# Rebalancing the mixer loop: the fold of the S5 output matrices is split between GpSimd and ScalarE, the value copy moves, and projection matmuls are respread

A Trainium2 kernel in raw Bass, reviewed for correctness before it was run.

## The reference

~~~python
import math
import jax, jax.numpy as jnp
from jax import lax
import numpy as np
D_MODEL = 1024
BATCH = 1
SEQ = 256
DEPTH = 2
ATTN_WIDTH = D_MODEL // 2
HEAD_DIM = 64
N_ATTN_HEADS = ATTN_WIDTH // HEAD_DIM
DILATED_PATTERNS = ((128, 1), (512, 4), (2048, 16))
REL_BUCKETS = 32
REL_MAX_DISTANCE = 1024
SSM_WIDTH = D_MODEL - ATTN_WIDTH
SSM_GROUP = 16
SSM_GROUPS = SSM_WIDTH // SSM_GROUP
SSM_STATE = 64
STEP_MIN = 1e-3
STEP_MAX = 1e-1
PEER_HEADS = 8
PEER_KEYS = 128
PEER_EXPERTS = PEER_KEYS * PEER_KEYS
PEER_QUERY_DIM = 128
PEER_TOPK = 16
PEER_CHUNK = 128
EPS = 1e-6
NEG_INF = -1e30
kernel_name = "hybrid_dilated_attn_s5_peer_encoder"
def _rmsnorm(x, g):
    x32 = x.astype(jnp.float32)
    y = x32 * lax.rsqrt(jnp.mean(x32 * x32, axis=-1, keepdims=True) + EPS) * g.astype(jnp.float32)
    return y.astype(x.dtype)
def _t5_buckets(rel):
    half = REL_BUCKETS // 2
    max_exact = half // 2
    n = np.abs(rel)
    large = max_exact + (np.log(np.maximum(n, 1) / max_exact)
                         / np.log(REL_MAX_DISTANCE / max_exact) * (half - max_exact)).astype(np.int32)
    large = np.minimum(large, half - 1)
    return (np.where(rel > 0, half, 0) + np.where(n < max_exact, n, large)).astype(np.int32)
def _band_structure(length, dilation, half):
    blk = half
    nb = -(-length // blk)
    ql = np.arange(blk)[:, None]
    t = np.arange(3 * blk)[None, :]
    delta = t - blk - ql
    key_pos = (np.arange(nb)[:, None, None] - 1) * blk + t[None]
    valid = (np.abs(delta)[None] <= half) & (key_pos >= 0) & (key_pos < length)
    buckets = _t5_buckets(delta * dilation)
    return nb, valid, buckets
def _dilated_band_attention(q, k, v, rel_bias, window, dilation):
    bsz, seq, heads, hd = q.shape
    half = window // (2 * dilation)
    blk = half
    length = seq // dilation
    nb, valid, buckets = _band_structure(length, dilation, half)
    pad = nb * blk - length
    def to_sub(t):
        return t.reshape(bsz, length, dilation, heads, hd).transpose(0, 2, 3, 1, 4)
    qs = jnp.pad(to_sub(q), ((0, 0), (0, 0), (0, 0), (0, pad), (0, 0)))
    qs = qs.reshape(bsz, dilation, heads, nb, blk, hd)
    def windows(t):
        tp = jnp.pad(to_sub(t), ((0, 0), (0, 0), (0, 0), (blk, pad + blk), (0, 0)))
        tp = tp.reshape(bsz, dilation, heads, nb + 2, blk, hd)
        return jnp.concatenate([tp[:, :, :, :-2], tp[:, :, :, 1:-1], tp[:, :, :, 2:]], axis=4)
    kw, vw = windows(k), windows(v)
    bias = jnp.transpose(rel_bias[buckets], (2, 0, 1)).astype(jnp.float32)
    logits = jnp.einsum('brhnqd,brhnkd->brhnqk', qs, kw,
                        preferred_element_type=jnp.float32) * (hd ** -0.5)
    logits = jnp.where(valid[None, None, None], logits + bias[None, None, :, None], NEG_INF)
    m = jnp.max(logits, axis=-1, keepdims=True)
    p = jnp.exp(logits - m)
    s = jnp.sum(p, axis=-1, keepdims=True)
    o = jnp.einsum('brhnqk,brhnkd->brhnqd', p, vw.astype(jnp.float32)) / s
    lse = (m + jnp.log(s))[..., 0]
    o = o.reshape(bsz, dilation, heads, nb * blk, hd)[:, :, :, :length]
    o = o.transpose(0, 3, 1, 2, 4).reshape(bsz, seq, heads, hd)
    lse = lse.reshape(bsz, dilation, heads, nb * blk)[:, :, :, :length]
    lse = lse.transpose(0, 3, 1, 2).reshape(bsz, seq, heads)
    return o, lse
def _dilated_attention_mixture(q, k, v, rel_bias):
    outs, lses = zip(*[_dilated_band_attention(q, k, v, rel_bias, w, d) for w, d in DILATED_PATTERNS])
    weights = jax.nn.softmax(jnp.stack(lses), axis=0)
    return jnp.sum(weights[..., None] * jnp.stack(outs), axis=0)
def _ssm_combine(e_i, e_j):
    a_i, b_i = e_i
    a_j, b_j = e_j
    return a_j * a_i, a_j * b_i + b_j
def _s5_bidirectional(u, lam_re, lam_im, log_step, b_re, b_im, c_re, c_im, d_skip):
    bsz, seq, _ = u.shape
    f32 = jnp.float32
    u_g = u.astype(f32).reshape(bsz, seq, SSM_GROUPS, SSM_GROUP)
    lam = lax.complex(lam_re.astype(f32), lam_im.astype(f32))
    step = jnp.exp(log_step.astype(f32))[..., None]
    lam_bar = jnp.exp(lam * step)
    b = lax.complex(b_re.astype(f32), b_im.astype(f32))
    b_bar = ((lam_bar - 1.0) / lam)[..., None] * b
    c = lax.complex(c_re.astype(f32), c_im.astype(f32))
    u_c = u_g.astype(jnp.complex64)
    y = d_skip.astype(f32).reshape(SSM_GROUPS, SSM_GROUP) * u_g
    for direction, rev in ((0, False), (1, True)):
        bu = jnp.einsum('bsgc,gpc->bsgp', u_c, b_bar[direction])
        a = jnp.broadcast_to(lam_bar[direction], (1, seq, SSM_GROUPS, SSM_STATE))
        _, states = lax.associative_scan(_ssm_combine, (a, bu), axis=1, reverse=rev)
        y = y + jnp.einsum('bsgp,gcp->bsgc', states, c[direction]).real
    return y.reshape(bsz, seq, SSM_WIDTH)
def _peer(h, w_query, sub_keys, expert_u, expert_v):
    bsz, seq, dm = h.shape
    f32 = jnp.float32
    q = (h @ w_query).reshape(bsz, seq, PEER_HEADS, PEER_QUERY_DIM)
    half = PEER_QUERY_DIM // 2
    s1 = jnp.einsum('bshk,hnk->bshn', q[..., :half], sub_keys[0], preferred_element_type=f32)
    s2 = jnp.einsum('bshk,hnk->bshn', q[..., half:], sub_keys[1], preferred_element_type=f32)
    t1, i1 = lax.top_k(s1, PEER_TOPK)
    t2, i2 = lax.top_k(s2, PEER_TOPK)
    cand = (t1[..., :, None] + t2[..., None, :]).reshape(bsz, seq, PEER_HEADS, PEER_TOPK * PEER_TOPK)
    top_s, top_c = lax.top_k(cand, PEER_TOPK)
    e1 = jnp.take_along_axis(i1, top_c // PEER_TOPK, axis=-1)
    e2 = jnp.take_along_axis(i2, top_c % PEER_TOPK, axis=-1)
    experts = e1 * PEER_KEYS + e2
    gates = jax.nn.softmax(top_s, axis=-1)
    n_chunk = (bsz * seq) // PEER_CHUNK
    sel = PEER_HEADS * PEER_TOPK
    hc = h.reshape(n_chunk, PEER_CHUNK, dm)
    ec = experts.reshape(n_chunk, PEER_CHUNK, sel)
    gc = gates.reshape(n_chunk, PEER_CHUNK, sel)
    def chunk(args):
        h_c, e_c, g_c = args
        act = jax.nn.gelu(jnp.einsum('td,ted->te', h_c, expert_u[e_c], preferred_element_type=f32),
                          approximate=False)
        out = jnp.einsum('te,ted->td', g_c * act, expert_v[e_c].astype(f32))
        return out.astype(h.dtype)
    return lax.map(chunk, (hc, ec, gc)).reshape(bsz, seq, dm)
def setup_inputs(seed: int = 0) -> dict:
    key = jax.random.key(seed)
    ks = jax.random.split(key, 24)
    f32 = jnp.float32
    def nrm(k, shape, scale):
        return jax.random.normal(k, shape, f32) * scale
    mix_in = 3 * ATTN_WIDTH + SSM_WIDTH
    ssm_shape = (DEPTH, 2, SSM_GROUPS, SSM_STATE)
    return {
        "x": nrm(ks[0], (BATCH, SEQ, D_MODEL), 1.0),
        "w_in": nrm(ks[1], (DEPTH, D_MODEL, mix_in), D_MODEL ** -0.5),
        "w_out": nrm(ks[2], (DEPTH, D_MODEL, D_MODEL), D_MODEL ** -0.5),
        "rel_bias": nrm(ks[3], (REL_BUCKETS, N_ATTN_HEADS), 0.5),
        "g_attn": 1.0 + nrm(ks[4], (DEPTH, ATTN_WIDTH), 0.05),
        "g_ssm": 1.0 + nrm(ks[5], (DEPTH, SSM_WIDTH), 0.05),
        "norm_mix": 1.0 + nrm(ks[6], (DEPTH, D_MODEL), 0.05),
        "norm_ffn": 1.0 + nrm(ks[7], (DEPTH, D_MODEL), 0.05),
        "lam_re": -0.5 + nrm(ks[8], ssm_shape, 0.01),
        "lam_im": math.pi * jnp.arange(SSM_STATE, dtype=f32) + nrm(ks[9], ssm_shape, 0.01),
        "log_step": jax.random.uniform(ks[10], (DEPTH, 2, SSM_GROUPS), f32,
                                       minval=math.log(STEP_MIN), maxval=math.log(STEP_MAX)),
        "b_re": nrm(ks[11], (DEPTH, 2, SSM_GROUPS, SSM_STATE, SSM_GROUP), (2 * SSM_GROUP) ** -0.5),
        "b_im": nrm(ks[12], (DEPTH, 2, SSM_GROUPS, SSM_STATE, SSM_GROUP), (2 * SSM_GROUP) ** -0.5),
        "c_re": nrm(ks[13], (DEPTH, 2, SSM_GROUPS, SSM_GROUP, SSM_STATE), (2 * SSM_STATE) ** -0.5),
        "c_im": nrm(ks[14], (DEPTH, 2, SSM_GROUPS, SSM_GROUP, SSM_STATE), (2 * SSM_STATE) ** -0.5),
        "d_skip": nrm(ks[15], (DEPTH, SSM_WIDTH), 1.0),
        "w_glu": nrm(ks[16], (DEPTH, SSM_WIDTH, 2 * SSM_WIDTH), SSM_WIDTH ** -0.5),
        "w_query": nrm(ks[17], (DEPTH, D_MODEL, PEER_HEADS * PEER_QUERY_DIM), D_MODEL ** -0.5),
        "sub_keys": nrm(ks[18], (DEPTH, 2, PEER_HEADS, PEER_KEYS, PEER_QUERY_DIM // 2),
                         (PEER_QUERY_DIM // 2) ** -0.5),
        "expert_u": nrm(ks[19], (DEPTH, PEER_EXPERTS, D_MODEL), D_MODEL ** -0.5),
        "expert_v": nrm(ks[20], (DEPTH, PEER_EXPERTS, D_MODEL), PEER_HEADS ** -0.5),
        "norm_final": 1.0 + nrm(ks[21], (D_MODEL,), 0.05),
    }
def reference(x, w_in, w_out, rel_bias, g_attn, g_ssm, norm_mix, norm_ffn, lam_re, lam_im,
              log_step, b_re, b_im, c_re, c_im, d_skip, w_glu, w_query, sub_keys,
              expert_u, expert_v, norm_final):
    bsz, seq, _ = x.shape
    for l in range(DEPTH):
        h = _rmsnorm(x, norm_mix[l])
        proj = h @ w_in[l]
        q = proj[..., :ATTN_WIDTH].reshape(bsz, seq, N_ATTN_HEADS, HEAD_DIM)
        k = proj[..., ATTN_WIDTH:2 * ATTN_WIDTH].reshape(bsz, seq, N_ATTN_HEADS, HEAD_DIM)
        v = proj[..., 2 * ATTN_WIDTH:3 * ATTN_WIDTH].reshape(bsz, seq, N_ATTN_HEADS, HEAD_DIM)
        u = proj[..., 3 * ATTN_WIDTH:]
        attn = _dilated_attention_mixture(q, k, v, rel_bias)
        attn = attn.reshape(bsz, seq, ATTN_WIDTH).astype(x.dtype)
        y = jax.nn.gelu(_s5_bidirectional(u, lam_re[l], lam_im[l], log_step[l], b_re[l], b_im[l],
                                          c_re[l], c_im[l], d_skip[l]).astype(x.dtype),
                        approximate=False)
        ab = y @ w_glu[l]
        ssm = ab[..., :SSM_WIDTH] * jax.nn.sigmoid(ab[..., SSM_WIDTH:])
        mix = jnp.concatenate([_rmsnorm(attn, g_attn[l]), _rmsnorm(ssm, g_ssm[l])], axis=-1)
        x = x + mix @ w_out[l]
        x = x + _peer(_rmsnorm(x, norm_ffn[l]), w_query[l], sub_keys[l], expert_u[l], expert_v[l])
    return _rmsnorm(x, norm_final)
_drawn_inputs = setup_inputs
def setup_inputs(seed=0):
    import zlib
    import numpy as np
    out = dict(_drawn_inputs(seed))
    spreads = {}
    factors = {}
    for name, (base, spread) in spreads.items():
        noise = np.random.default_rng([zlib.crc32(name.encode()), seed]).standard_normal(out[name].shape)
        drawn = base * np.exp(spread * noise) if base else spread * noise
        out[name] = __import__('jax').numpy.asarray(drawn.astype(out[name].dtype))
    for name, factor in factors.items():
        out[name] = (out[name] * factor).astype(out[name].dtype)
    return out
~~~

## The kernel before

This version passed the check below.

Parts that the change does not touch are left out, as marked.

~~~python
import concourse.bass as bass
from concourse import mybir
from contextlib import ExitStack
F32 = mybir.dt.float32
F32R = mybir.dt.float32r
U32 = mybir.dt.uint32
ALU = mybir.AluOpType
ACT = mybir.ActivationFunctionType
AX = mybir.AxisListType
P = 128
D = 1024
S = 256
DEPTH = 2
AW = 512
HD = 64
NH = 8
NQ = 4
DC = D // P
TT = S // P
NT = 8
PH = 8
PK = 128
TOPK = 16
EPS = 1e-6
ROUND = 12582912.0
GRID14 = 768.0
TWO_PI_A = 6.28125
TWO_PI_B = 0.0019353071795864769
INV_TWO_PI = 0.15915494309189535
TWO_PI_BELOW = 6.28318501
HALF_PI = 1.5707963267948966
LOWEST = -3.0e38
NCONST = 3 * P + 32
TOEP = 2 * S
EARLY = 32
HOT = 8
assert HOT * PK == D
def encoder(nc, x, w_in, w_out, w_glu, w_query, keys, expert_u, expert_v, rel_bias, gains,
            norm_final, ssm_par, ssm_b, ssm_c, consts, bucket_rows, out):
    ctx = ExitStack()
    with ctx:
        def sb(name, shape, dt=F32):
            return ctx.enter_context(nc.sbuf_tensor(name, shape, dt))
        def sem(name):
            return ctx.enter_context(nc.semaphore(name))
# ... lines 46 to 143 left out
        ps = ctx.enter_context(nc.psum_tensor("ps", [P, 8, 512], F32))
        toep_d = nc.dram_tensor("toep_scratch", [NH, TOEP], F32, kind="Internal")
        x_d = nc.dram_tensor("x_scratch", [P, TT * D], F32, kind="Internal")
# ... lines 147 to 247 left out
        def _(sp):
# ... lines 249 to 263 left out
            with sp.Fori(0, DEPTH) as l:
# ... lines 265 to 270 left out
                for s in range(2):
                    load_u(l, s, s)
                def load_w(it, kind, n, signal):
                    sp.dma_start(w_slot[:, kind:kind + n, :, :],
                                 w_in[bass.ds(it, 1), :, kind * D:(kind + n) * D].rearrange("o p n -> (o p) n")
                                 .rearrange("p (m k n) -> p m k n", m=n, k=DC)).then_inc(signal, 16)
                def load_c(it):
# ... lines 278 to 289 left out
                with sp.Fori(0, NQ - 1) as q:
# ... lines 291 to 297 left out
                    load_w(it + 1, 0, 2, s_w_qk)
                    sp.wait_ge(s_c_tmp, 1 + it + 1)
                    load_c(it + 1)
                    sp.wait_ge(s_proj, 3 * it + 6)
# ... lines 302 to 305 left out
                sp.dma_start(w_glu_sb, w_glu[bass.ds(l, 1), :, :].rearrange("o p n -> (o p) n")
                             .rearrange("p (k n) -> p k n", k=4)).then_inc(s_wglu, 16)
                sp.wait_ge(s_y, 2 + (l + 1) * NT * NQ)
                sp.dma_start(w_out_sb, w_out[bass.ds(l, 1), :, :].rearrange("o p n -> (o p) n")
                             .rearrange("p (k n) -> p k n", k=DC)).then_inc(s_wout, 16)
# ... lines 311 to 353 left out
        def _(pe):
# ... lines 355 to 364 left out
            with pe.Fori(0, DEPTH) as l:
                pe.wait_ge(s_toep_sb, 1)
                pe.wait_ge(s_xn, 2 * l + 1)
                transposes(xn, s_tr)
                def project(q, kind, lo, hi):
                    it = l * NQ + q
                    if lo == 0 and kind == 3:
                        pe.wait_ge(s_w_u, 16 * (it + 1))
                        pe.wait_ge(s_v_sb, 1 + it)
                    if lo == 0 and kind == 0:
                        pe.wait_ge(s_w_qk, 16 * (it + 1))
                        pe.wait_ge(s_qk_sb, 1 + it)
                    if lo == 0 and kind == 2:
                        pe.wait_ge(s_w_v, 16 * (it + 1))
                        pe.wait_ge(s_u_sb, it + 1)
                    if kind == 2:
                        for a in range(lo, hi):
                            for k in range(DC):
                                m = pe.matmul(ps[:, 1, a * P:(a + 1) * P], hT[:, k, a * P:(a + 1) * P],
                                              w_slot[:, 2, k, :], start=(k == 0), stop=(k == DC - 1))
                    else:
                        bank, o = {3: (1, S), 0: (0, 0), 1: (0, S)}[kind]
                        for k in range(lo, hi):
                            m = pe.matmul(ps[:, bank, o:o + S], w_slot[:, kind, k, :], hT[:, k, :],
                                          start=(k == 0), stop=(k == DC - 1))
                    if hi == (TT if kind == 2 else DC) and kind != 0:
                        m.then_inc(s_proj, 1)
                def b_product(q, n):
# ... lines 393 to 403 left out
                def c_product(q, n):
                    it = l * NQ + q
                    if n % NT == 0:
                        pe.wait_ge(s_ysum, 1 + it + n // NT)
                        pe.wait_ge(s_c, 1 + it + n // NT + 1)
                    pe.wait_ge(s_outc, 1 + it * NT + n + 1)
                    pe.wait_ge(s_outs, it * NT + n + 1)
                    k, o = n % NT // 2, (n % 2) * S
                    terms = ((0, outc[:, n % 2, 0, :]), (1, outs[:, n % 2, 1, :]),
                             (2, outs[:, n % 2, 0, :]), (2, outc[:, n % 2, 1, :]))
                    for j, (kind, rhs) in enumerate(terms):
                        m = pe.matmul(ps[32 * k:32 * k + 32, 7, o:o + S], c_sb[:, kind, n % NT, :], rhs,
                                      start=(j == 0), stop=(j == 3))
                    m.then_inc(s_y, 1)
                def scores(q, head):
                    it = l * NQ + q
                    pe.wait_ge(s_qk_sb, 1 + it + 1)
                    pe.wait_ge(s_attn, 1 + it)
                    for a in range(TT):
                        dst = ps[:, 2 + head, a * S:(a + 1) * S]
                        pe.matmul(dst, antiident, bias[:, bass.ds(q * 2 + head, 1), P - a * P:P - a * P + S]
                                  .rearrange("p o n -> p (o n)"), start=True, stop=False)
                        m = pe.matmul(dst, qT[head * HD:(head + 1) * HD, a * P:(a + 1) * P],
                                      kT[head * HD:(head + 1) * HD, :], start=False, stop=True)
                    m.then_inc(s_score, 1)
                def prob_transposes(q, head):
                    it = l * NQ + q
                    pe.wait_ge(s_exp, it * 2 + head + 1)
                    pe.wait_ge(s_pT, 1 + it * 2 + head)
                    for a in range(TT):
                        for b in range(TT):
                            o = a * S + b * P
                            m = pe.transpose(ps[:, 4, o:o + P], probs[:, 2 * head + a, b * P:(b + 1) * P],
                                             ident)
                    m.then_inc(s_ptr, 1)
                def values(q, head):
                    it = l * NQ + q
                    pe.wait_ge(s_v_sb, 1 + it + 1)
                    pe.wait_ge(s_pT, 1 + it * 2 + head + 1)
                    for a in range(TT):
                        s = 2 * head + a
                        for b in range(TT):
                            m = pe.matmul(ps[:, 2, s * HD:(s + 1) * HD], pT[:, a, b, :],
                                          v_sb[:, b, head * HD:(head + 1) * HD],
                                          start=(b == 0), stop=(b == TT - 1))
                    if head:
                        m.then_inc(s_pv, 1)
                def mix_block(q, more):
                    for n in range(1, NT + 1 if more else NT):
                        if n + 2 < NT or more:
                            b_product(q, n + 2)
                        if n in (1, 2):
                            scores(q, n - 1)
                        if more:
                            for kind, lo, hi in {1: ((3, 0, 4),), 2: ((3, 4, 8),), 3: ((0, 0, 5),),
                                                 4: ((0, 5, 8), (1, 0, 2)), 5: ((1, 2, 6),),
                                                 6: ((1, 6, 8), (2, 0, 1)), 7: ((2, 1, 2),), 8: ()}[n]:
                                project(q + 1, kind, lo, hi)
                        c_product(q, n)
                        if n in (5, 6):
                            values(q, n - 5)
                        if n in (4, 5):
                            prob_transposes(q, n - 4)
                pe.wait_ge(s_hT, (2 * l + 1) * DC)
                for kind in (3, 0, 1, 2):
                    project(0, kind, 0, TT if kind == 2 else DC)
                b_product(0, 0)
                b_product(0, 1)
                b_product(0, 2)
                c_product(0, 0)
                with pe.Fori(0, NQ - 1) as q:
                    pe.wait_ge(s_bias, 16 * (l + 1))
                    mix_block(q, True)
                mix_block(NQ - 1, False)
                pe.wait_ge(s_wglu, 16 * (l + 1))
                pe.wait_ge(s_yT, 1 + NQ * (l + 1))
                pe.wait_ge(s_attn, 1 + NQ * (l + 1))
                for a in range(TT):
                    for half in range(2):
                        for k in range(4):
                            m = pe.matmul(ps[:, 2 * a + half, :], yT[:, k, a * P:(a + 1) * P],
                                          w_glu_sb[:, k, half * AW:(half + 1) * AW],
                                          start=(k == 0), stop=(k == 3))
                    m.then_inc(s_glu, 1)
                pe.wait_ge(s_mixn, l + 1)
                transposes(mixn, s_mixtr)
                pe.wait_ge(s_mixT, (l + 1) * DC)
                pe.wait_ge(s_wout, 16 * (l + 1))
                for a in range(TT):
                    for half in range(2):
                        for k in range(DC):
                            m = pe.matmul(ps[:, 4 + 2 * a + half, :], mixT[:, k, a * P:(a + 1) * P],
                                          w_out_sb[:, k, half * 512:(half + 1) * 512],
# ... lines 497 to 579 left out
        def _(act):
            def fenced():
                act.activation(fence[0:1, 0:1], fence[0:1, 1:2], ACT.Copy)
            act.wait_ge(s_toep_mm, 1)
            act.activation(toep_sb, ps[0:NH, 0, :], ACT.Copy).then_inc(s_toep_sb, 1)
            act.wait_ge(s_memset, 1)
            def squares(src, n, j, scratch):
                return act.activation(scratch[:, 0:n], src, ACT.Square, accum_out=stat[:, j:j + 1])
            with act.Fori(0, DEPTH) as l:
# ... lines 589 to 594 left out
                act.drain()
                act.activation(stat[:, 2:4], stat[:, 0:2], ACT.Sqrt, bias=eps_c, scale=1.0 / D).then_inc(s_rms, 1)
                act.wait_ge(s_par, 16 * (l + 1))
                act.activation(sm[:, 0, :], par[:, 2, :], ACT.Exp).then_inc(s_p1, 1)
                act.wait_ge(s_p2, l + 1)
                act.activation(sm[:, 3, :], sm[:, 2, :], ACT.Exp)
                act.activation(sm[:, 9, :], sm[:, 7, :], ACT.Sin, scale=TWO_PI_BELOW)
                act.activation(sm[:, 8, :], sm[:, 7, :], ACT.Abs)
                act.drain()
                act.activation(sm[:, 10, :], sm[:, 8, :], ACT.Sin, scale=-TWO_PI_BELOW, bias=half_pi_c)\
                    .then_inc(s_p3, 1)
                act.wait_ge(s_gain, 16 * (l + 1))
                for c in range(DC):
                    act.wait_ge(s_tr, l * DC + c // 2 + 1)
                    act.activation(hT[:, c, :], ps[:, c // 2, (c % 2) * S:(c % 2 + 1) * S], ACT.Copy,
                                   scale=g_mix[:, c:c + 1]).then_inc(s_hT, 1)
                def angles(q, half):
                    tiles = slice(half * NT // 2, (half + 1) * NT // 2)
                    act.wait_ge(s_turns, 2 * (l * NQ + q) + half + 1)
                    act.activation(tab[:, 1, tiles, :], tab[:, 0, tiles, :], ACT.Abs)
                    act.drain()
                    act.activation(tab[:, 0, tiles, :], tab[:, 0, tiles, :], ACT.Sin, scale=TWO_PI_BELOW)
                    act.activation(tab[:, 1, tiles, :], tab[:, 1, tiles, :], ACT.Sin, scale=-TWO_PI_BELOW,
                                   bias=half_pi_c).then_inc(s_tab, 1)
                def copy_u(q):
                    act.drain()
                    act.wait_ge(s_proj, 3 + 3 * (l * NQ + q) + 1)
                    fenced()
                    for r, src in enumerate((ps[:, 1, S:2 * S], ps[:, 1, S:2 * S][:, ::-1])):
                        m = act.activation(u_all[:, bass.ds(q, 1), r, :].rearrange("p o t -> p (o t)"), src, ACT.Copy)
                    m.then_inc(s_u_sb, 1)
                def copy_qk(q):
                    act.wait_ge(s_proj, 3 + 3 * (l * NQ + q) + 2)
                    act.activation(qT, ps[:, 0, 0:S], ACT.Copy, scale=HD ** -0.5)
                    act.activation(kT, ps[:, 0, S:2 * S], ACT.Copy).then_inc(s_qk_sb, 1)
                def copy_v(q):
                    act.wait_ge(s_proj, 3 + 3 * (l * NQ + q) + 3)
                    act.wait_ge(s_pv, 1 + l * NQ + q)
                    act.activation(v_sb, ps[:, 1, 0:S].rearrange("p (a n) -> p a n", a=TT), ACT.Copy)\
                        .then_inc(s_v_sb, 1)
                def mix_block(q, more):
                    it = l * NQ + q
                    angles(q, 1)
                    if more:
                        copy_u(q + 1)
                    for head in range(2):
                        act.wait_ge(s_max, it * 2 + head + 1)
                        for a in range(TT):
                            s = 2 * head + a
                            m = act.activation(probs[:, s, :], ps[:, 2 + head, a * S:(a + 1) * S], ACT.Exp,
                                               bias=stat[:, 8 + s:9 + s], accum_out=stat[:, 12 + s:13 + s])
                        m.then_inc(s_exp, 1)
                    for head in range(2):
                        if head and more:
                            angles(q + 1, 0)
                        act.wait_ge(s_ptr, 1 + it * 2 + head + 1)
                        act.activation(pT, ps[:, 4, :].rearrange("p (s a n) -> p s a n", s=2, a=TT), ACT.Copy)\
                            .then_inc(s_pT, 1)
                    if more:
                        copy_qk(q + 1)
                        copy_v(q + 1)
                    act.drain()
                    act.wait_ge(s_ysum, 1 + it + 1)
                    fenced()
                    act.activation(yT[:, bass.ds(q, 1), :].rearrange("p o n -> p (o n)"), ysum[:, 1, :],
                                   ACT.Gelu).then_inc(s_yT, 1)
                angles(0, 0)
                copy_u(0)
                copy_qk(0)
                copy_v(0)
                with act.Fori(0, NQ - 1) as q:
                    mix_block(q, True)
                mix_block(NQ - 1, False)
                for a in range(TT):
                    act.wait_ge(s_glu, l * TT + a + 1)
                    act.activation(ssm[:, a, :], ps[:, 2 * a + 1, :], ACT.Sigmoid).then_inc(s_sig, 1)
                act.wait_ge(s_attn, 1 + NQ * (l + 1))
                for a in range(TT):
                    squares(attn[:, a, :], AW, 16 + a, probs_f[:, a * AW:(a + 1) * AW])
                act.drain()
                for a in range(TT):
                    act.wait_ge(s_ssm, l * TT + a + 1)
                    squares(ssm[:, a, :], AW, 18 + a, probs_f[:, a * AW:(a + 1) * AW])
                act.drain()
                act.activation(stat[:, 20:24], stat[:, 16:20], ACT.Sqrt, bias=eps_c, scale=1.0 / AW)\
                    .then_inc(s_rms, 1)
                for c in range(DC):
                    act.wait_ge(s_mixtr, l * (DC // 2) + c // 2 + 1)
                    act.activation(mixT[:, c, :], ps[:, c // 2, (c % 2) * S:(c % 2 + 1) * S], ACT.Copy,
                                   scale=g_cat[:, c:c + 1]).then_inc(s_mixT, 1)
                act.wait_ge(s_x1, l + 1)
                for a in range(TT):
                    if a:
                        act.drain()
                    squares(xs[:, a, :], D, a, probs_f)
                act.drain()
                act.activation(stat[:, 2:4], stat[:, 0:2], ACT.Sqrt, bias=eps_c, scale=1.0 / D).then_inc(s_rms, 1)
                for c in range(DC):
                    act.wait_ge(s_tr, l * DC + DC // 2 + c // 2 + 1)
                    act.activation(hT[:, c, :], ps[:, c // 2, (c % 2) * S:(c % 2 + 1) * S], ACT.Copy,
                                   scale=g_ffn[:, c:c + 1]).then_inc(s_hT, 1)
                act.drain()
                act.activation(h_hl[:, 0, :, :], hT, ACT.Copy).then_inc(s_hhi, 1)
                def high_u(c, s, pair):
                    act.wait_ge(s_u_ld[s], 16 * (l * (PK // 2) + pair + 1))
                    act.wait_ge(s_u_mm, 2 + l * PK + c - 1)
                    act.activation(u_hl[s][:, 0, :, :], u_raw[s][:, :, :], ACT.Copy).then_inc(s_u_hi, 1)
                def high_v(c, s, pair):
                    act.wait_ge(s_v_ld[s], 16 * (l * (PK // 2) + pair + 1))
                    act.wait_ge(s_v_mm, 2 + l * PK + c - 1)
                    act.activation(v_hl[s][:, 0, :], v_raw[s][:, :], ACT.Copy).then_inc(s_v_hi, 1)
                def gelu_early(c, s):
                    act.drain()
# ... lines 708 to 718 left out
                with act.Fori(0, PH // 2) as hp:
                    for s in range(2):
# ... lines 721 to 723 left out
                        act.wait_ge(s_q, ih + 1)
                        act.activation(qh, ps[:, 6, 0:S], ACT.Copy).then_inc(s_qh, 1)
                        for j in range(2):
                            c = hp * 8 + s * 4 + j
# ... lines 728 to 730 left out
                        act.wait_ge(s_sc_used, 1 + ih)
                        act.activation(sc, ps[:, 0:2, 0:S].rearrange("p b (a n) -> p b a n", a=TT), ACT.Copy)\
                            .then_inc(s_sc_sb, 1)
                        for j in range(2):
# ... lines 735 to 739 left out
                act.wait_ge(s_seltr, l + 1)
                act.activation(sel_T[:, 0:2, :], ps[:, 2, :].rearrange("p (k t) -> p k t", k=2), ACT.Copy)
                act.activation(sel_T[:, 2, :], ps[:, 3, 0:S], ACT.Copy).then_inc(s_selT, 1)
                with act.Fori(0, S // 16) as i:
                    for j in range(4):
# ... lines 745 to 747 left out
                        act.activation(gates[:, EARLY:PK, bass.ds(i * 16 + j * 4, 4)],
                                       ps[:, j, :].rearrange("p (t c) -> p c t", c=PK)[:, EARLY:PK, :],
                                       ACT.Copy).then_inc(s_gates, 1)
                high_v(0, 0, 0)
                high_v(1, 1, 0)
# ... lines 753 to 770 left out
            act.drain()
            act.activation(stat[:, 2:4], stat[:, 0:2], ACT.Sqrt, bias=eps_c, scale=1.0 / D).then_inc(s_rms, 1)
        @block.vector
        def _(dve):
# ... lines 775 to 779 left out
            dve.sem_inc(s_gates, 4)
            for counter in (s_u_mm, s_v_mm, s_gelu, s_pp, s_drive, s_y):
                dve.sem_inc(counter, 2)
            dve.sem_inc(s_proj, 3)
            dve.sem_inc(s_state, 4)
            dve.sem_inc(s_bu, NT)
            for counter in (s_layer, s_c, s_c_tmp, s_qk_sb, s_v_sb, s_attn, s_pT, s_pv, s_outc, s_ysum, s_yT,
                            s_ptr, s_sc, s_sc_sb, s_sc_used):
                dve.sem_inc(counter, 1)
            def tt(o, a, b, op):
                return dve.tensor_tensor(o, a, b, op)
            with dve.Fori(0, DEPTH) as l:
# ... lines 792 to 804 left out
                dve.drain()
                dve.tensor_scalar(whole, turns, ROUND, ROUND, ALU.add, ALU.subtract)
                dve.drain()
                dve.scalar_tensor_tensor(theta, whole, -TWO_PI_A, theta, ALU.mult, ALU.add)
                dve.drain()
                dve.scalar_tensor_tensor(theta, whole, -TWO_PI_B, theta, ALU.mult, ALU.add)
                dve.drain()
                dve.tensor_scalar(sm[:, 6, :], theta, INV_TWO_PI, None, ALU.mult)
# ... lines 813 to 815 left out
                dve.tensor_copy(phi, sm[:, 6, :]).then_inc(s_p2, 1)
                dve.tensor_scalar(sm[:, 11, :], sm[:, 6, :], GRID14, GRID14, ALU.add, ALU.subtract)
                dve.drain()
                dve.tensor_tensor(sm[:, 12, :], sm[:, 6, :], sm[:, 11, :], ALU.subtract)
                dve.drain()
                n_all = NQ * NT
# ... lines 822 to 825 left out
                dve.drain()
                dve.tensor_scalar(angle_t, angle, ROUND, ROUND, ALU.add, ALU.subtract)
                dve.drain()
                tt(angle, angle, angle_t, ALU.subtract)
                dve.drain()
                tt(angle_t, wide(12), ab, ALU.mult)
                dve.drain()
                tt(angle, angle, angle_t, ALU.add)
                dve.wait_ge(s_p3, l + 1)
                sin, cos = sm[:, 9, :], sm[:, 10, :]
# ... lines 836 to 841 left out
                dve.drain()
                dve.tensor_scalar(re, re, -1.0, None, ALU.add)
                tt(den, den, tmp, ALU.add)
                dve.drain()
                dve.reciprocal(den, den)
                tt(f_re, re, lr, ALU.mult)
                tt(tmp, im, li, ALU.mult)
                dve.drain()
                tt(f_re, f_re, tmp, ALU.add)
                tt(f_im, im, lr, ALU.mult)
                dve.drain()
                tt(tmp, re, li, ALU.mult)
                dve.drain()
                tt(f_im, f_im, tmp, ALU.subtract)
                tt(f_re, f_re, den, ALU.mult)
                dve.drain()
# ... lines 858 to 887 left out
                def scan(q, n):
                    s, it = n % 2, l * NQ + q
                    dve.wait_ge(s_drive, 2 + it * NT + n + 1)
                    dve.wait_ge(s_y, it * NT + n + 1)
                    r_all = col(mag, q * NT + n).broadcast_to([P, S])
                    for r in range(2):
                        dve.tensor_tensor_scan(state[:, s, r, :], r_all, drive[:, s, r, :], 0.0,
                                               ALU.mult, ALU.add).then_inc(s_state, 1)
                    dve.wait_ge(s_state, 4 + 2 * (it * NT + n + 1))
                    tt(outs[:, s, :, :], state[:, s, :, :], two(0, n), ALU.mult).then_inc(s_outs, 1)
# ... lines 898 to 902 left out
                def attn_out(q):
# ... lines 904 to 910 left out
                    m.then_inc(s_attn, 1)
                def mix_block(q, more):
                    it = l * NQ + q
                    for n in range(1, NT + 1 if more else NT):
# ... lines 915 to 920 left out
                        scan(q, n)
                        if n == 4 and more:
                            block_turns(q + 1, 0)
                        if n == 7:
                            attn_out(q)
                    dve.wait_ge(s_y, 2 + (it + 1) * NT)
                    dve.scalar_tensor_tensor(ysum[:, 0, :],
                                             u_all[:, bass.ds(q, 1), 0, :].rearrange("p o t -> p (o t)"),
                                             col(d_skip, q), ps[:, 7, 0:S], ALU.mult, ALU.add)
                    dve.drain()
                    dve.wait_ge(s_yT, 1 + it)
                    tt(ysum[:, 1, :], ysum[:, 0, :], ps[:, 7, S:2 * S][:, ::-1], ALU.add).then_inc(s_ysum, 1)
                dve.wait_ge(s_tr, l * DC + DC // 2)
                dve.memset(fence[:, 2:3], 0.0)
# ... lines 935 to 951 left out
                for a in range(TT):
                    for half in range(2):
                        dve.wait_ge(s_wo, 4 * l + 2 * a + half + 1)
                        o = xs[:, a, half * 512:(half + 1) * 512]
                        m = tt(o, o, ps[:, 4 + 2 * a + half, :], ALU.add)
                m.then_inc(s_x1, 1)
                dve.wait_ge(s_rms, 3 * l + 3)
# ... lines 959 to 963 left out
                dve.wait_ge(s_hhi, l + 1)
                tt(h_hl[:, 1, :, :], hT, h_hl[:, 0, :, :].bitcast(F32), ALU.subtract).then_inc(s_hlo, 1)
                def top16(src, spare, vals, idx):
                    for a, b, v, i in zip(src, spare, vals, idx):
# ... lines 968 to 979 left out
                with dve.Fori(0, PH) as h:
# ... lines 981 to 989 left out
                    tt(cand, t16[:, 0, :, :].unsqueeze(3).broadcast_to([P, TT, 16, 16]),
                       t16[:, 1, :, :].unsqueeze(2).broadcast_to([P, TT, 16, 16]), ALU.add)
                    dve.drain()
                    cf = [cand[:, a, :, :].rearrange("p i j -> p (i j)") for a in range(TT)]
# ... lines 994 to 998 left out
                    tt(sel[:, 2, :, bass.ds(h, 1), :].rearrange("p a o j -> p a (o j)"), top,
                       top[:, :, 0:1].broadcast_to([P, TT, TOPK]), ALU.subtract)
                    dve.drain()
                    dve.tensor_copy(rank, rank_u)
# ... lines 1003 to 1012 left out
                    for b in range(2):
                        dve.tensor_reduce(sel[:, b, :, bass.ds(h, 1), :].rearrange("p a o j -> p a (o j)"),
                                          pick[:, b, :, :, :], AX.X, ALU.add)
                    dve.drain()
                dve.memset(fence[:, 2:3], 0.0).then_inc(s_topd, 1)
                dve.wait_ge(s_gexp, l + 1)
                dve.tensor_reduce(gsum, sel[:, 2, :, :, :], AX.X, ALU.add)
                dve.drain()
                dve.reciprocal(gsum, gsum)
# ... lines 1022 to 1051 left out
                def low_v(c, s):
                    dve.wait_ge(s_v_hi, l * PK + c + 1)
                    tt(v_hl[s][:, 1, :], v_raw[s][:, :], v_hl[s][:, 0, :].bitcast(F32), ALU.subtract)\
                        .then_inc(s_v_lo, 1)
                def weights_early(c, s):
# ... lines 1057 to 1059 left out
                    dve.drain()
                    tt(w_hl[s][:, 1, :], g, w_hl[s][:, 0, :].bitcast(F32), ALU.subtract).then_inc(s_wt, 1)
                def weights(c, s):
                    n = l * PK + c
# ... lines 1064 to 1068 left out
                    dve.drain()
                    tt(w_hl[s][:, 1, :], act_w[:, s, :], w_hl[s][:, 0, :].bitcast(F32), ALU.subtract)\
                        .then_inc(s_wt, 1)
                dve.drain()
# ... lines 1073 to 1082 left out
                        low_v(c + 1, 1 - s)
                weights(PK - 2, 0)
                low_v(PK - 1, 1)
                weights(PK - 1, 1)
                dve.wait_ge(s_v_mm, 2 + (l + 1) * PK)
                dve.wait_ge(s_xback, 16 * (l + 1))
                for a in range(TT):
                    for half in range(2):
                        o = xs[:, a, half * 512:(half + 1) * 512]
                        m = tt(o, o, ps[:, 2 * a + half, :], ALU.add)
                m.then_inc(s_layer, 1)
            dve.wait_ge(s_rms, 3 * DEPTH + 1)
            dve.reciprocal(stat[:, 4:6], stat[:, 2:4])
            dve.wait_ge(s_gfin, 16)
            dve.drain()
            for a in range(TT):
                m = dve.scalar_tensor_tensor(xn[:, a, :], xs[:, a, :], stat[:, 4 + a:5 + a], gfin,
                                             ALU.mult, ALU.mult)
            m.then_inc(s_fin, 1)
        @block.gpsimd
        def _(pool):
            def tt(o, a, b, op):
                return pool.tensor_tensor(o, a, b, op)
            def low_u(l, c, s):
                pool.wait_ge(s_u_hi, l * PK + c + 1)
                tt(u_hl[s][:, 1, :, :], u_raw[s][:, :, :], u_hl[s][:, 0, :, :].bitcast(F32), ALU.subtract)\
                    .then_inc(s_u_lo, 1)
            with pool.Fori(0, DEPTH) as l:
                def c_terms(q):
                    it = l * NQ + q
                    def f(i):
                        return sm[:, i, bass.ds(q * NT, NT)].unsqueeze(2).broadcast_to([P, NT, 32])
                    cre, cim = c_raw[:, :, 0, :], c_raw[:, :, 1, :]
                    pool.drain()
                    pool.wait_ge(s_coef, l + 1)
                    pool.wait_ge(s_c_ld, 16 * (it + 1))
                    tt(fence[:, 3:4], fence[:, 4:5], fence[:, 4:5], ALU.add)
                    tt(c_tmp[:, 0, :, :], cre, f(17), ALU.mult)
                    tt(c_tmp[:, 1, :, :], cim, f(18), ALU.mult)
                    tt(c_tmp[:, 2, :, :], cre, f(20), ALU.mult)
                    tt(c_tmp[:, 3, :, :], cim, f(19), ALU.mult).then_inc(s_c_tmp, 1)
                def fold_c(q):
                    it = l * NQ + q
                    pool.drain()
                    pool.wait_ge(s_y, 2 + it * NT)
                    tt(c_sb[:, 0, :, :], c_tmp[:, 0, :, :], c_tmp[:, 1, :, :], ALU.subtract)
                    tt(c_sb[:, 1, :, :], c_tmp[:, 1, :, :], c_tmp[:, 0, :, :], ALU.subtract)
                    tt(c_sb[:, 2, :, :], c_tmp[:, 2, :, :], c_tmp[:, 3, :, :], ALU.add).then_inc(s_c, 1)
                def drives(q, n):
                    s, it = n % 2, l * NQ + q
                    pool.wait_ge(s_pp, 2 + it * NT + n + 1)
                    pool.wait_ge(s_state, 2 * (it * NT + n) + 2)
                    tt(drive[:, s, 0, :], turn[:, s, 0, :], turn2[:, s, 1, :], ALU.add)
                    tt(drive[:, s, 1, :], turn[:, s, 1, :], turn2[:, s, 0, :], ALU.subtract).then_inc(s_drive, 1)
                def turn_out(q, n):
                    it = l * NQ + q
                    pool.wait_ge(s_state, 4 + 2 * (it * NT + n + 1))
                    pool.wait_ge(s_y, it * NT + n + 1)
                    tt(outc[:, n % 2, :, :], state[:, n % 2, :, :], over(tab[:, 1, n % NT, :], 2), ALU.mult)\
                        .then_inc(s_outc, 1)
                def mix_block(q, more):
                    for n in range(1, NT + 1 if more else NT):
                        if n + 1 < NT or more:
                            drives(q, n + 1)
                        if n == NT:
                            fold_c(q + 1)
                        turn_out(q, n)
                        if n == 5 and more:
                            c_terms(q + 1)
                c_terms(0)
                fold_c(0)
                drives(0, 0)
                drives(0, 1)
                turn_out(0, 0)
                with pool.Fori(0, NQ - 1) as q:
                    mix_block(q, True)
                mix_block(NQ - 1, False)
                with pool.Fori(0, EARLY // 2 + 1) as i:
                    for s in range(2):
                        low_u(l, i * 2 + s, s)
                with pool.Fori(0, S // 16) as i:
                    for b in range(2):
                        pool.drain()
                        pool.wait_ge(s_hot1, (l * (S // 16) + i) * 2 + b + 1)
                        tt(fence[:, 3:4], fence[:, 4:5], fence[:, 4:5], ALU.add)
                        tt(hot1[b], hot1[b], sel_T[:, 2, bass.ds(i * 16 + b * HOT, HOT)].unsqueeze(2)
                           .broadcast_to([P, HOT, PK]), ALU.mult).then_inc(s_gated, 1)
                with pool.Fori(0, (PK - EARLY) // 2 - 1) as i:
                    for s in range(2):
                        low_u(l, i * 2 + s + EARLY + 2, s)
def kernel(x, w_in, w_out, rel_bias, g_attn, g_ssm, norm_mix, norm_ffn, lam_re, lam_im, log_step,
           b_re, b_im, c_re, c_im, d_skip, w_glu, w_query, sub_keys, expert_u, expert_v, norm_final):
    import numpy as np
    import concourse.bacc as bacc
    from concourse.bass_utils import run_bass_kernel_spmd
    f32 = np.float32
    L = DEPTH
    def lay(a, shape, perm, to):
        return np.ascontiguousarray(np.asarray(a).reshape(shape).transpose(perm).reshape(to))
    def columns(a, n):
        return np.asarray(a).reshape(L, n, P).transpose(0, 2, 1)
    a_w_in = lay(w_in, (L, DC, P, 4, NQ, P), (0, 4, 2, 3, 1, 5), (L * NQ, P, DC * 512))
    a_w_out = lay(w_out, (L, DC, P, D), (0, 2, 1, 3), (L, P, DC * D))
    a_w_glu = lay(w_glu, (L, 4, P, D), (0, 2, 1, 3), (L, P, 4 * D))
    a_w_query = lay(w_query, (L, DC, P, PH, P), (0, 3, 2, 1, 4), (L * PH, P, DC * P))
    a_keys = lay(sub_keys, (L, 2, PH, PK, 64), (0, 2, 1, 4, 3), (L * PH, P, PK))
    a_u = lay(expert_u, (L, PK, PK, DC, P), (0, 1, 4, 3, 2), (L * PK, P, DC * P))
# ... lines 1190 to 1231 left out
    args = [nc.dram_tensor(f"in_{k}", a.shape, mybir.dt.from_np(a.dtype), kind="ExternalInput").ap()
            for k, a in ins.items()]
    args.append(nc.dram_tensor("out_x", (S, D), F32, kind="ExternalOutput").ap())
# ... lines 1235 to 1238 left out
~~~

## The change

The change evens out the per-block pipeline of the mixer. GpSimd forms the two combined C terms in place in `c_tmp`, and ScalarE then copies them, one with a negated scale, into the three planes of `c_sb`. This takes the fold and its wait on the output matmuls off GpSimd's critical path. The projection matmuls for the next block are spread differently over the eight steps, with the value projection ending in step 8, and ScalarE copies the values only after the Gelu.

~~~diff
--- before.py
+++ after.py
@@ -454,11 +454,11 @@
                             b_product(q, n + 2)
                         if n in (1, 2):
                             scores(q, n - 1)
                         if more:
-                            for kind, lo, hi in {1: ((3, 0, 4),), 2: ((3, 4, 8),), 3: ((0, 0, 5),),
-                                                 4: ((0, 5, 8), (1, 0, 2)), 5: ((1, 2, 6),),
-                                                 6: ((1, 6, 8), (2, 0, 1)), 7: ((2, 1, 2),), 8: ()}[n]:
+                            for kind, lo, hi in {1: ((3, 0, 6),), 2: ((3, 6, 8), (0, 0, 2)), 3: ((0, 2, 6),),
+                                                 4: ((0, 6, 8), (1, 0, 2)), 5: ((1, 2, 5),),
+                                                 6: ((1, 5, 8),), 7: ((2, 0, 1),), 8: ((2, 1, 2),)}[n]:
                                 project(q + 1, kind, lo, hi)
                         c_product(q, n)
                         if n in (5, 6):
                             values(q, n - 5)
@@ -631,8 +631,15 @@
                     act.wait_ge(s_proj, 3 + 3 * (l * NQ + q) + 3)
                     act.wait_ge(s_pv, 1 + l * NQ + q)
                     act.activation(v_sb, ps[:, 1, 0:S].rearrange("p (a n) -> p a n", a=TT), ACT.Copy)\
                         .then_inc(s_v_sb, 1)
+                def copy_c(q):
+                    it = l * NQ + q
+                    act.wait_ge(s_c_tmp, 1 + it + 1)
+                    act.wait_ge(s_y, 2 + it * NT)
+                    act.activation(c_sb[:, 0, :, :], c_tmp[:, 0, :, :], ACT.Copy)
+                    act.activation(c_sb[:, 1, :, :], c_tmp[:, 0, :, :], ACT.Copy, scale=-1.0)
+                    act.activation(c_sb[:, 2, :, :], c_tmp[:, 2, :, :], ACT.Copy).then_inc(s_c, 1)
                 def mix_block(q, more):
                     it = l * NQ + q
                     angles(q, 1)
                     if more:
@@ -651,15 +658,18 @@
                         act.activation(pT, ps[:, 4, :].rearrange("p (s a n) -> p s a n", s=2, a=TT), ACT.Copy)\
                             .then_inc(s_pT, 1)
                     if more:
                         copy_qk(q + 1)
-                        copy_v(q + 1)
+                        copy_c(q + 1)
                     act.drain()
                     act.wait_ge(s_ysum, 1 + it + 1)
                     fenced()
                     act.activation(yT[:, bass.ds(q, 1), :].rearrange("p o n -> p (o n)"), ysum[:, 1, :],
                                    ACT.Gelu).then_inc(s_yT, 1)
+                    if more:
+                        copy_v(q + 1)
                 angles(0, 0)
+                copy_c(0)
                 copy_u(0)
                 copy_qk(0)
                 copy_v(0)
                 with act.Fori(0, NQ - 1) as q:
@@ -1115,20 +1125,17 @@
                     cre, cim = c_raw[:, :, 0, :], c_raw[:, :, 1, :]
                     pool.drain()
                     pool.wait_ge(s_coef, l + 1)
                     pool.wait_ge(s_c_ld, 16 * (it + 1))
+                    pool.wait_ge(s_c, 1 + it)
                     tt(fence[:, 3:4], fence[:, 4:5], fence[:, 4:5], ALU.add)
                     tt(c_tmp[:, 0, :, :], cre, f(17), ALU.mult)
                     tt(c_tmp[:, 1, :, :], cim, f(18), ALU.mult)
                     tt(c_tmp[:, 2, :, :], cre, f(20), ALU.mult)
-                    tt(c_tmp[:, 3, :, :], cim, f(19), ALU.mult).then_inc(s_c_tmp, 1)
-                def fold_c(q):
-                    it = l * NQ + q
+                    tt(c_tmp[:, 3, :, :], cim, f(19), ALU.mult)
                     pool.drain()
-                    pool.wait_ge(s_y, 2 + it * NT)
-                    tt(c_sb[:, 0, :, :], c_tmp[:, 0, :, :], c_tmp[:, 1, :, :], ALU.subtract)
-                    tt(c_sb[:, 1, :, :], c_tmp[:, 1, :, :], c_tmp[:, 0, :, :], ALU.subtract)
-                    tt(c_sb[:, 2, :, :], c_tmp[:, 2, :, :], c_tmp[:, 3, :, :], ALU.add).then_inc(s_c, 1)
+                    tt(c_tmp[:, 0, :, :], c_tmp[:, 0, :, :], c_tmp[:, 1, :, :], ALU.subtract)
+                    tt(c_tmp[:, 2, :, :], c_tmp[:, 2, :, :], c_tmp[:, 3, :, :], ALU.add).then_inc(s_c_tmp, 1)
                 def drives(q, n):
                     s, it = n % 2, l * NQ + q
                     pool.wait_ge(s_pp, 2 + it * NT + n + 1)
                     pool.wait_ge(s_state, 2 * (it * NT + n) + 2)
@@ -1143,15 +1150,12 @@
                 def mix_block(q, more):
                     for n in range(1, NT + 1 if more else NT):
                         if n + 1 < NT or more:
                             drives(q, n + 1)
-                        if n == NT:
-                            fold_c(q + 1)
                         turn_out(q, n)
                         if n == 5 and more:
                             c_terms(q + 1)
                 c_terms(0)
-                fold_c(0)
                 drives(0, 0)
                 drives(0, 1)
                 turn_out(0, 0)
                 with pool.Fori(0, NQ - 1) as q:
~~~

## The check

The check is the build for the chip, then a run in the instruction-level simulator with its race detector on. The run must end, and the outputs must be finite and agree with the reference within bounds. The ways it can end:

A. it passes
B. a data race: two accesses to the same memory (SBUF, PSUM or DRAM) that nothing orders, a PSUM bank conflict among them
C. a semaphore race: a wait that different increments can meet, or an increment or clear that is not ordered with a wait and can change what the wait sees
D. deadlock or hang: instructions wait on each other for ever, whether the build finds the cycle, the simulator stops, or the run times out
E. NaN or inf turns up in an output or on the way
F. wrong values: finite, but they differ from the reference by more than the check allows
G. a read of memory that was never written or still holds another tile's data, or an access out of bounds
H. the build refuses the kernel: no space, an operand or instruction that the hardware rules do not allow, or a check of the builder such as low-precision accumulation
I. the chip stops the program with an error

## The review, before the run

**`c_tmp` (GpSimd writes, ScalarE now reads).** The read side is ordered by `act.wait_ge(s_c_tmp, 1 + it + 1)`. The single increment now sits on the last in-place add, after both results exist. The multiplies and the in-place operations are separated by `pool.drain()`. One increment on the last of several GpSimd writes is the pattern the old `fold_c` used.

The overwrite side is new, because `c_terms(q + 1)` must not run over ScalarE's read. `pool.wait_ge(s_c, 1 + it)` covers it. `s_c` starts at 1, `copy_c(0)` makes it 2, and `c_terms(1)` waits for 2. Each layer has one `copy_c(0)` and three in the loop, which is four, or NQ. Layer 1 therefore starts by waiting for 5, which is the value reached.

**`c_sb` (ScalarE writes, PE reads).** `c_product` waits `s_c >= 1 + it + n // NT + 1`, which `copy_c` of that block meets. Rewriting is held by `act.wait_ge(s_y, 2 + it * NT)`. For block 1 that is 10, meaning eight products done. PE cannot pass 10 before the new `s_c`, because product (q, 8) waits for it. The three copies with one increment on the last match `copy_u` and `copy_qk`.

**Semaphores.** `s_c` and `s_c_tmp` still get DVE's initial 1. ScalarE's first increment of `s_c` follows `s_c_tmp`, which follows `s_coef` from DVE, so initial and running increments are ordered. `s_c_tmp` still rises once per block, so SP's `load_c` wait keeps its meaning for `c_raw`.

**Deadlock inside the loop.** `copy_c(q + 1)` needs product (q, 7). Before it, ScalarE needs nothing from PE later than the transposes of steps 4 and 5 and the key projection that ends in step 6. PE's step 7 needs `s_w_v`, `s_u_sb`, and the outputs of tile 7, none of which come after `copy_c` on ScalarE.

`copy_v(q + 1)` now follows the Gelu, which needs `s_ysum` of block q. DVE makes that after product (q, 7) and after its step 8. PE issues b_product (q, 10) and the last value matmul before it stops at product (q, 8). PE next needs `s_v_sb` at step 1 of the next block, and nothing that leads to it depends on that step. No cycle appears.

**Deadlock at the start of a layer.** `copy_c(0)` stands before `copy_u(0)`, so ScalarE now waits for `s_coef` and the first C load before it releases u. This is the place that deserves the least trust, because the increment of `s_coef` and SP's first `load_c` are in lines not shown. `s_coef` guards `sm[:, 17..20]`. The shown coefficient arithmetic precedes the scan code, so neither signal should depend on u.

**Projection split.** Kind 3 runs 0–6 and 6–8. Kind 0 runs 0–2, 2–6 and 6–8. Kind 1 runs 0–2, 2–5 and 5–8. Kind 2 runs 0–1 and 1–2. Every range is covered once, each `lo == 0` piece still triggers its waits, and `s_proj` still rises in the order u, k, v. SP's reload waits therefore stay valid.

**PSUM.** In bank 0, q is complete before k starts. The Trainium skill (PSUM — Partial Sum Buffer) says a starting matmul clears the written-bits of its whole bank in the quadrants it writes, so two groups that both start there must not be open together. In bank 1, u closes in step 2 and v opens in step 7 behind `s_u_sb`. `copy_v` is followed by the next u only through `s_v_sb`. The GLU writes to banks 0 and 1 wait for the last `s_yT`, which follows `copy_v(3)` on ScalarE.

**Removed waits.** GpSimd no longer waits for product (q, 7) before `turn_out(q, 8)`. That call has its own `s_y` wait for product (q, 6), the previous reader of the same `outc` slot. `v_sb` is still guarded by `s_pv`.

**Numerics and shapes.** Plane 1 was c1 − c0 and is now −(c0 − c1), which is exact. Shapes are [128, 8, 32] on both sides. All three planes are written. ScalarE's Copy with a constant scale is already used in `copy_qk`.

Chances: A 0.86, B 0.04, C 0.02, D 0.04, E 0.005, F 0.015, G 0.005, H 0.01, I 0.005.

Forecast: A

## The result

The version passed the check.

## Which parts matter

Each of these was run through the same check:

- the change without its part at lines 1119 to 1119 (from `tt(fence[:, 3:4], fence[:, 4:5], fence[:, 4:5], ALU.add)`) of the kernel before: passed the check
- the change without its part at lines 1123 to 1130 (from `tt(c_tmp[:, 3, :, :], cim, f(19), ALU.mult).then_inc(s_c_tmp, 1)`) of the kernel before: gave wrong values ("output 0 (1, 256, 1024): relative error 5.207e-02 (under 2e-2 is asked for); farthest at (0, 116, 90): -0.9074708819389343 for -1.1940644979476929")

## Why

The fold of the C terms now crosses two engines, so the risk is in two buffers, `c_tmp` and `c_sb`, and in the moved copies on ScalarE.

**The fold itself.** GpSimd forms the four products and then, after `pool.drain()`, overwrites plane 0 with plane 0 minus plane 1 and plane 2 with plane 2 plus plane 3. `s_c_tmp` rises only on that last add. `copy_c` copies plane 0, its negation and plane 2.

One run decides that this part is needed. Lines 1123 to 1130 were put back while `copy_c` stayed and the `fold_c` calls stayed removed. `s_c_tmp` then rose after the raw products, and ScalarE copied unfolded terms. The semaphore counts still balanced, so that run ended, with a relative error of 5.207e-02.

**Overwriting `c_tmp`.** `c_terms(q + 1)` must not run over the read in `copy_c(q)`. The change adds `pool.wait_ge(s_c, 1 + it)`, which for block q + 1 asks for `it + 2`, with `it` counted for block q. The run without that line passed, and the code shows why.

GpSimd issues `turn_out(q, 5)` just before `c_terms(q + 1)`, and that call waits for `s_y` at `it * NT + 6`. `s_y` starts at 2, so four products of block q are done, product 0 among them. That product had waited for `s_c` at `it + 2`, the same value.

The layer boundary works the same way. `turn_out(3, 7)` waits for `s_y` at 32, so 30 products are done. Product 24, the first of block 3, had waited for `s_c` at 5, which is what `c_terms(0)` asks for in layer 1. In layer 0 the wait is for 1, the initial value. The added wait is redundant in every trip.

**Overwriting `c_sb`.** `act.wait_ge(s_y, 2 + it * NT)` holds the copies until PE has finished every product of the previous block. For block 1 that is 10, or eight products. At the start of layer 1 it is 34, and a layer issues 1 + 24 + 7 = 32 products. A threshold one lower would let the last product still read `c_sb` while it changes (not run). In the other direction, product (q, 8) waits for the new `s_c`.

**Liveness.** In code order on PE, the value projection of step 8 comes before product (q, 8). `copy_c(q + 1)` on ScalarE needs product (q, 7), and the Gelu needs `s_ysum`. `copy_v(q + 1)` after the Gelu needs that projection and `s_pv`. None of these needs anything behind product (q, 8). PE first needs `s_v_sb` at step 1 of the next trip, or at step 5 of the layer's last block, which projects nothing. At the start of a layer, `copy_c(0)` stands before `copy_u(0)`. The run ended, so `s_coef` and the first C load do not wait on `copy_u(0)`.

**PSUM.** The u projection closes in step 2. The v projection opens in step 7 behind `pe.wait_ge(s_u_sb, it + 1)`. The next u waits for `s_v_sb`. The GLU matmuls wait for the last `s_yT`, which comes after `copy_v(3)` on ScalarE.

**Not settled.** No run drops the `s_y` wait in `copy_c`, the move of `copy_v` or the new projection split. Whether the change is faster is not shown.

## On a chip

One increment on the last of two GpSimd writes to `c_tmp`, and one on the last of three ScalarE writes to `c_sb`, stand for all of them; the simulator accepted this and no chip run is shown. The Trainium skill (GPSIMD Engine Reference) ties an instruction's completion to its own writes having landed in SBUF, so whether the earlier write has also landed rests on in-order execution that this kernel already relied on in its old `fold_c`.

## The review in hindsight

The forecast was right. The deciding steps were the count of `s_c` over both layers, the `s_y` threshold worked out for block 1, and the liveness argument in which nothing that `copy_v(q + 1)` needs stands behind product (q, 8). The place named as least trusted, `copy_c(0)` before `copy_u(0)`, was settled by the run ending.

One step was correct but incomplete. The review wrote that "`pool.wait_ge(s_c, 1 + it)` covers it" and treated that line as what protects `c_tmp`. It did not ask whether an earlier wait on GpSimd already implied it. `turn_out(q, 5)`, the call just before, waits for products whose first member had itself waited for the same value of `s_c`. The run without the line passed. The verdict was not affected.

The review covered the numerics in a short paragraph, and the order of the fold before its signal under `c_tmp`; the run with the fold left out is the one that failed. Its reading of the folded planes was correct.

## What to carry to other kernels

When arithmetic moves from one engine to another, check that the part removed from the old place reappears before the signal the new reader waits on. With counts that balance, a missing fold can give wrong values and no hang, as it did here. For a newly added wait, look one call back on the same engine: an earlier wait may already imply it through another engine, as the counts here show and the run without the `s_c` wait bears out. Work out the semaphore values at the layer boundary as well as inside the loop.
